# A change to a kernel

A Trainium2 kernel in Tile. Each change is traced through the code before it is run; then its result is given, and at the end why.

## The inputs

From the reference program:

~~~python
D_MODEL = 2048
BATCH = 1
SEQ = 256
DEPTH = 1
HEAD_DIM = 128
N_ATT_HEADS = D_MODEL // (2 * HEAD_DIM)
N_RET_HEADS = D_MODEL // (2 * HEAD_DIM)
D_ATT = N_ATT_HEADS * HEAD_DIM
D_RET = N_RET_HEADS * HEAD_DIM
D_MIX = D_ATT + D_RET
D_IN_PROJ = 3 * D_ATT + 4 * D_RET
DILATED_PATTERNS = ((128, 1), (512, 4), (2048, 16))
RET_CHUNK = 128
D_FF = -(-(8 * D_MODEL) // (3 * 256)) * 256
EPS = 1e-6
kernel_name = 'hybrid_dilated_attn_retention_block'
_drawn_inputs = setup_inputs
def setup_inputs(seed: int = 0) -> dict:
    key = jax.random.key(seed)
    ks = jax.random.split(key, 16)
    f32 = jnp.float32
    nrm = lambda k, shape, scale: jax.random.normal(k, shape, f32) * scale
    gain = lambda k, shape: 1.0 + 0.01 * jax.random.normal(k, shape, f32)
    base = np.log(-np.log(1.0 - 2.0 ** (-5.0 - np.arange(N_RET_HEADS)))).astype(np.float32)
    base = jnp.asarray(base)[None, :]
    return {
        'x': jax.random.normal(ks[0], (BATCH, SEQ, D_MODEL), f32),
        'norm_mix_w': gain(ks[1], (DEPTH, D_MODEL)),
        'w_in': nrm(ks[2], (DEPTH, D_MODEL, D_IN_PROJ), D_MODEL ** -0.5),
        'ret_decay_fwd': base + 0.05 * jax.random.normal(ks[3], (DEPTH, N_RET_HEADS), f32),
        'ret_decay_bwd': base + 0.05 * jax.random.normal(ks[4], (DEPTH, N_RET_HEADS), f32),
        'ret_norm_w': gain(ks[5], (DEPTH, D_RET)),
        'w_out': nrm(ks[6], (DEPTH, D_MIX, D_MODEL), D_MIX ** -0.5),
        'norm_ffn_w': gain(ks[7], (DEPTH, D_MODEL)),
        'w_gate': nrm(ks[8], (DEPTH, D_MODEL, D_FF), D_MODEL ** -0.5),
        'w_up': nrm(ks[9], (DEPTH, D_MODEL, D_FF), D_MODEL ** -0.5),
        'w_down': nrm(ks[10], (DEPTH, D_FF, D_MODEL), D_FF ** -0.5),
        'norm_final_w': gain(ks[11], (D_MODEL,)),
    }
def setup_inputs(seed=0):
    import zlib
    import numpy as np
    out = dict(_drawn_inputs(seed))
    spreads = {}
    factors = {'norm_mix_w': 5.845, 'ret_norm_w': 8.0, 'norm_ffn_w': 8.0, 'norm_final_w': 5.812}
    for name, (base, spread) in spreads.items():
        noise = np.random.default_rng([zlib.crc32(name.encode()), seed]).standard_normal(out[name].shape)
        drawn = base * np.exp(spread * noise) if base else spread * noise
        out[name] = __import__('jax').numpy.asarray(drawn.astype(out[name].dtype))
    for name, factor in factors.items():
        out[name] = (out[name] * factor).astype(out[name].dtype)
    return out
~~~

## The kernel

This version passes the check below. Lines that stand in the diff are not repeated here, as marked.

~~~python
import math
from contextlib import ExitStack
import concourse.bass as bass
import concourse.tile as tile
from concourse import mybir
from concourse._compat import with_exitstack
from concourse.masks import make_identity
F32 = mybir.dt.float32
F32R = mybir.dt.float32r
AF = mybir.ActivationFunctionType
ALU = mybir.AluOpType
AX = mybir.AxisListType
P = 128
D = 2048
S = 256
DH = 128
NH = 8
FF = 5632
EPS = 1e-6
KT = D // P
NB = 512
SCALE = DH ** -0.5
NEG = -1e30
GROUPS = ((0, 4, 4), (4, 8, 4), (8, 11, 2))
INPUT = (((0, 0), (1, 0)), ((2, 0), (2, 1)), ((0, 1), (1, 1)), ((3, 0), (4, 0)), ((5, 0), (6, 0)), ((3, 1), (4, 1)), ((5, 1), (6, 1)))
# ... lines 26 to 34 stand in the diff
    "short": "1a 5a H 2a C T 3a C 6a C 7a C M C 4a C C C",
    "final": "1a 5a 2a C 3a C 6a C 7a M C 4a K K K K Z",
}
def steps_of(kind):
    out, k = [], 4 * sum(w[0] == "1" for w in ORDERS[kind].split())
    for w in ORDERS[kind].split():
        if w in "CK":
            out.append((w, k))
            k += 1
        elif w[0].isdigit():
            out.append((int(w[0]), "ab".index(w[1])))
        else:
            out.append((w, 0))
    return out
def tiles_of(kind):
    out = []
    for what, n in steps_of(kind):
        if what in ("C", "K"):
            out.append(n)
        else:
            out += [(n, r, c) for r, c in {1: [(0, 0), (0, 1), (1, 1)], 2: [(1, 0)]}.get(what, [])]
    return out
def kinds_gu():
    out = []
    for lo, hi, _ in GROUPS:
        out.append(["gu_first" if fb == 0 else "main" for fb in range(lo, hi)])
    return out
def kinds_dn():
    return [["short", "final"] if s == 2 else ["main", "main"] for _, _, s in GROUPS]
@with_exitstack
def encoder_layer(ctx: ExitStack, tc: tile.TileContext, xT, x, gains, gain_f, decay, tab, bias, w_st, y):
    nc = tc.nc
    const = ctx.enter_context(tc.tile_pool(name="const", bufs=1))
    rawp = ctx.enter_context(tc.tile_pool(name="rawp", bufs=1))
    wsp = ctx.enter_context(tc.tile_pool(name="wsp", bufs=5))
    actp = ctx.enter_context(tc.tile_pool(name="actp", bufs=24))
    resp = ctx.enter_context(tc.tile_pool(name="resp", bufs=4))
    tmp = ctx.enter_context(tc.tile_pool(name="tmp", bufs=8))
    psm = ctx.enter_context(tc.tile_pool(name="banks", bufs=8, space=bass.MemoryType.PSUM))
    flat = "p f t -> p (f t)"
    def atile(name):
        return actp.tile([P, 2, 2, S], F32R, tag="act", name=name)
    def ttile(name):
        return tmp.tile([P, 2, S], F32, tag="tmp", name=name)
    def ps1(name):
        return psm.tile([P, 2 * S], F32, tag="psm", name=name)
    def halves(ps):
        return ps.rearrange("p (i t) -> p i t", i=2)
    zero = actp.tile([P, NB], F32R, tag="act", name="zero")
    nc.gpsimd.memset(zero.bitcast(F32), 0.0)
    nw = const.tile([P, 2 * KT + NH], F32, name="nw")
    nc.scalar.dma_start(nw, gains)
    ident = const.tile([P, P], F32, name="ident")
    make_identity(nc, ident)
    mean_h = const.tile([P, 1], F32, name="mean_h")
    nc.gpsimd.memset(mean_h, 1.0 / DH)
    mhalf = const.tile([P, 4], F32, name="mhalf")
    nc.gpsimd.memset(mhalf, -0.5)
    rates = const.tile([P, 2 * NH], F32, name="rates")
    r1 = const.tile([P, 2], F32, name="r1")
# ... lines 95 to 101 stand in the diff
            tc.add_manual_dep(
                ins, queue[ins.engine].name,
                mybir.DependencyInfo(mybir.DependencyClass.NoSync, mybir.DependencyReason.DATA), reason="stream",
            )
        queue[ins.engine] = ins
    def copy(out, src, func=AF.Copy, **kw):
        ch(nc.scalar.activation(out, src, func, **kw))
    def tt(out, x, y, op):
        ch(nc.vector.tensor_tensor(out, x, y, op=op))
    def stt(out, x, s, y, op0, op1):
        ch(nc.vector.scalar_tensor_tensor(out, x, s, y, op0=op0, op1=op1))
    def halved(to, src):
        copy(to[:, :, 0, :], src)
        tt(to[:, :, 1, :], src, to[:, :, 0, :].bitcast(F32), ALU.subtract)
    def weighed(to, src, w):
        for f in range(2):
            copy(to[:, f, 0, :], src[:, f, :], scale=w[:, f:f + 1])
            stt(to[:, f, 1, :], src[:, f, :], w[:, f:f + 1], to[:, f, 0, :].bitcast(F32), ALU.mult, ALU.subtract)
    def plus(out, other):
# ... lines 121 to 127 stand in the diff
        a = atile(f"sa_{name}")
        def add():
# ... lines 130 to 141 stand in the diff
    def factor(f, sums):
        ch(nc.vector.tensor_reduce(f, sums, axis=AX.X, op=ALU.add))
        ch(nc.vector.tensor_scalar(f, f, 1.0 / D, EPS, op0=ALU.mult, op1=ALU.add))
        ch(nc.gpsimd.tensor_tensor(f, f, mhalf[:, :f.shape[1]], op=ALU.pow))
# ... lines 146 to 155 stand in the diff
                    self.left[r] = self.left.get(r, 0) + (3 if what in ("C", "K") else 6)
                if what == "K":
                    for r in (4, 8):
                        self.left[r] += 3
            stream.extend((self, what, n) for what, n in self.steps)
        def bank(self, r):
# ... lines 162 to 172 stand in the diff
                    i, n = {2: (0, 0), 3: (0, 1), 4: (1, 0), 8: (1, 1)}[r]
                    self.end(self, i, n, self.banks[r])
                    self.left[r] = -1
        def quarter(self, src, q):
            f, i = divmod(q, 2)
            return [src[:, f, u, i * P:(i + 1) * P] for u in range(2)]
        def raw(self, home):
            return rawp.tile([P, 2, NB], F32, tag=f"raw{home}", name=f"raw{home}_{self.name}", bufs=homes[home])
        def load(self, home):
            raw = self.raw(home)
            nc.sync.dma_start(raw, next(tiles).rearrange("p (n c) -> p n c", c=NB))
            return raw
        def halve(self, raw):
            ws = wsp.tile([P, 2, 2, NB], F32R, tag="ws", name=f"ws_{self.name}")
            halved(ws, raw)
            return ws
        def prepare(self, what, m):
            if self.need:
                for p in ([m // 2] if what == "C" else [2 * m, 2 * m + 1]):
                    self.need(p)
            if what == "C" and self.fine:
                self.fine = False
                raw, src = self.raw("c"), next(tiles)
                ws = wsp.tile([P, 2, 2, NB], F32R, tag="ws", name=f"ws_{self.name}")
                for n in range(2):
                    nc.sync.dma_start(raw[:, n], src[:, n * NB:(n + 1) * NB])
                    copy(ws[:, n, 0], raw[:, n])
                    tt(ws[:, n, 1], raw[:, n], ws[:, n, 0].bitcast(F32), ALU.subtract)
                return ws
            if what == "C":
                return self.halve(self.load("c"))
            if what == "K":
                raw = self.load("c")
                out = []
                for n in range(2):
                    ws = actp.tile([P, 2, NB], F32R, tag="act", name=f"wl_{m}_{n}")
                    copy(ws[:, 0], raw[:, n])
                    tt(ws[:, 1], raw[:, n], ws[:, 0].bitcast(F32), ALU.subtract)
                    out.append(ws)
                return out
            if what == 1:
                r11, r12, r22 = (self.load(h) for h in ("c", "12", "22"))
                ws = self.halve(r11)
                t1 = self.raw("t")
                tt(t1, r11, r12, ALU.add)
                plus(r12, r22)
                for r, t in ((5, t1), (6, t1), (7, r12), (3, r22)):
                    self.raws[m, r] = t
                return ws
            if what == 2:
                self.raws[m, 2] = self.raws[m, 4] = self.load("22")
            ws = self.halve(self.raws[m, what])
            if what == 5:
                tt(self.raws[m, 5], self.raws[m, 5], self.raws[m, 3], ALU.add)
            elif what == 2:
# ... lines 228 to 257 stand in the diff
                self.hooks[what].pop(0)()
        def mid(self):
            b = self.banks
            p1, u, w, z = (ttile(f"part{n}_{self.name}").rearrange(flat) for n in range(4))
            self.share = {(0, 0): p1, (1, 0): u, (0, 1): w, (1, 1): z}
            v = ttile(f"v_{self.name}").rearrange(flat)
            copy(p1, b[1])
            tt(v, p1, b[6], ALU.subtract)
# ... lines 266 to 272 stand in the diff
            for (i, n), t in self.share.items():
                plus(ht[self.q + n][:, i], t)
    def turned(t, p, name):
        pt = halves(ps1(f"pt_{name}{p}"))
        for f in range(2):
            for i in range(2):
                ch(nc.tensor.transpose(pt[:, f, i * P:(i + 1) * P], t(i)[:, (2 * p + f) * P:(2 * p + f + 1) * P], ident))
        return pt
    def turn(t, name, dst, w=None, sums=None):
        for p in range(2):
            pt = turned(t, p, name)
# ... lines 284 to 302 stand in the diff
    def need(p):
        if n1[p] is not None:
            return
        t = ttile(f"x_{p}")
        w = nw[:, 2 * p:2 * p + 2]
        n1[p] = atile(f"n1_{p}")
        if p < 2:
            nc.sync.dma_start(t, xT[p])
# ... lines 311 to 335 stand in the diff
    def load_tables():
        nc.sync.dma_start(tabs, tab)
        nc.sync.dma_start(rates, decay.partition_broadcast(P))
        copy(rates, rates, AF.Exp)
    def scaled(block, *ns):
        for n in ns:
            for i in range(2):
                copy(block.share[i, n], block.share[i, n], scale=r1[:, i:i + 1])
    def values(block, n, dst, first):
        for i in range(2):
            v = actp.tile([P, 2, NB], F32R, tag="act", name=f"v{first}_{i}_{block.name}")
            t, r = block.share[i, n], r1[:, i:i + 1]
            copy(v[:, 0], t, scale=r)
            stt(v[:, 1], t, r, v[:, 0].bitcast(F32), ALU.mult, ALU.subtract)
            dst[i, first] = v
    def scores(q, k, f, name):
        ps = halves(ps1(f"ps_{name}"))
        for i in range(2):
            qh, ql = (q[:, f, u, i * P:(i + 1) * P] for u in range(2))
            for n, (a, b) in enumerate(((qh, k[:, f, 0, :]), (qh, k[:, f, 1, :]), (ql, k[:, f, 0, :]))):
                ch(nc.tensor.matmul(ps[:, i, :], a, b, start=n == 0, stop=n == 2))
        return ps
    def mix_values(v, j, pp, name):
        ps = halves(ps1(f"ps_{name}"))
        for f, p in enumerate(pp):
            c = (2 * j + f) % 4 * P
            for i in range(2):
                vh, vl = (v[i, j // 2][:, u, c:c + P] for u in range(2))
                for n, (a, b) in enumerate(((vh, p[:, i, 0, :]), (vh, p[:, i, 1, :]), (vl, p[:, i, 0, :]))):
# ... lines 365 to 377 stand in the diff
            for i in range(2):
                copy(s[f][:, i, :], s[f][:, i, :], AF.Exp, bias=st[f][:, i:i + 1], accum_out=st[f][:, 2 + i:3 + i])
        def norm(f):
            ch(nc.vector.reciprocal(st[f][:, 4:6], st[f][:, 2:4]))
# ... lines 382 to 457 stand in the diff
            for step, *args in steps:
                step(*args)
        return run
    prev = None
# ... lines 462 to 485 stand in the diff
    n2, n2_sums = [], []
    def load_residual(*js):
        for j in js:
            ht.append(resp.tile([P, 2, NB], F32, tag="res", name=f"ht{j}"))
            nc.sync.dma_start(ht[j], x[j])
    def square_ht(sums, q, i):
        square(ttile(f"q{q}_{i}").rearrange(flat), ht[q][:, i], accum_out=sums[:, i, q:q + 1])
    def end_out(block, i, n, bank):
        o = ht[block.q + n][:, i]
        tt(o, bank, o, ALU.add)
        later.append(lambda: square_ht(sums_h, block.q + n, i))
    def turn_n2(j):
        turn(lambda i: ht[j][:, i], f"n2_{j}", n2, nw[:, KT:2 * KT], n2_sums if j < 2 else None)
    for nb in range(2):
        if nb == 0:
            hooks = dict(into_out)
# ... lines 502 to 508 stand in the diff
            factor(r2, sums_h)
        for i in range(2):
            g = block.share[i, 0]
            copy(g, g, AF.Silu, scale=r2[:, i:i + 1])
        for i in range(2):
            g = block.share[i, 0]
            stt(g, block.share[i, 1], r2[:, i:i + 1], g, ALU.mult, ALU.mult)
    gl = []
    def load_gain():
        for i in range(2):
            t = actp.tile([P, 2, NB], F32, tag="act", name=f"gl{i}")
            nc.sync.dma_start(
                t, gain_f[i * 2 * NB:(i + 1) * 2 * NB].partition_broadcast(P).rearrange("p (n c) -> p n c", c=NB)
            )
            gl.append(t)
    def end_dn(block, i, n, bank):
        o = ht[block.q + n][:, i]
        tt(o, bank, o, ALU.add)
        block.ended += 1
        if not block.last:
            if block.ended == 4:
                block.add_parts()
            return
        if block.q == 0:
            later.append(lambda: square_ht(sums_y, n, i))
            later.append(lambda: tt(o, o, gl[0][:, n], ALU.mult))
            return
        square_ht(sums_y, block.q + n, i)
        if n == 1:
            f = facs[:, i:i + 1]
            factor(f, sums_y[:, i])
            for n in range(2):
                o = ht[n][:, i]
                copy(o, o, scale=f)
                nc.scalar.dma_start(y[i][:, n * NB:(n + 1) * NB], o)
                o = ht[2 + n][:, i]
                stt(o, o, f, gl[1][:, n], ALU.mult, ALU.mult)
                nc.sync.dma_start(y[i][:, (2 + n) * NB:(3 + n) * NB], o)
    for g, (lo, hi, s) in enumerate(GROUPS):
        h2, s2 = [], []
        hooks = {}
        for fb, kind in zip(range(lo, hi), kinds_gu()[g]):
            if fb == 0:
                hooks = {"T": [lambda: turn_n2(2), lambda: turn_n2(3)]}
            b = Block(f"gu{fb}", kind, n2, n2_sums, end_share, hooks)
            b.first = fb == 0
            def turn_h(b=b, h2=h2, s2=s2, keep=2 * (fb - lo) < s, fb=fb):
                turn(lambda i: b.share[i, 0], f"h2_{fb}", h2, sums=s2 if keep else None)
            hooks = {"H": [lambda b=b: gate(b)], "T": [turn_h]}
        last = g == len(GROUPS) - 1
        for nb, kind in enumerate(kinds_dn()[g]):
            if last and nb == 0:
                hooks["H"] = [lambda h=hooks["H"][0]: (h(), load_gain())]
            b = Block(f"d{g}_{nb}", kind, h2, s2, end_dn, hooks, "mid" if last else "end")
            b.q, b.last, b.ended = 2 * nb, last, 0
            hooks = {}
    work = [i for i, (_, what, _) in enumerate(stream) if what in ("C", "K") or isinstance(what, int)]
    ready, done = {}, 0
    for i, (b, what, m) in enumerate(stream):
        done += i in work
        for k in work[:done + AHEAD]:
            if k >= i and k not in ready:
                c, w, n = stream[k]
                ready[k] = c.prepare(w, n)
        if i == 0:
# ... lines 574 to 587 stand in the diff
    away = np.abs(t - s)
    count = (away <= 64).astype(np.int64) + (away % 4 == 0) + (away % 16 == 0)
    lnc = np.where(count > 0, np.log(np.maximum(count, 1)), NEG).astype(np.float32)
    full = np.stack([lnc - np.float32(2.0 ** -(h + 1)) * away.astype(np.float32) for h in range(NH)])
    return np.ascontiguousarray(full.reshape(NH, 2, P, S).transpose(0, 2, 1, 3))
def _tables(np):
    t = np.arange(S)[:, None]
    s = np.arange(S)[None, :]
    full = np.stack([-np.maximum(s - t, 0), -np.maximum(t - s, 0)]).astype(np.float32)
    return np.ascontiguousarray(full.reshape(2, 2, P, S).transpose(2, 0, 1, 3))
def kernel(**inputs):
    import numpy as np
    import concourse.bacc as bacc
    from concourse.bass_utils import run_bass_kernel_spmd as run
    def by_feature(w):
        return np.ascontiguousarray(w.reshape(-1, P).T)
    g = {k: np.asarray(v) for k, v in inputs.items()}
    w_st = []
    def stream(kind, w):
        for key in tiles_of(kind):
            if isinstance(key, tuple):
                m, r, c = key
                w_st.append(w[2 * m:2 * m + 2, r, :, c].transpose(1, 0, 2))
            else:
# ... lines 612 to 618 stand in the diff
    gate_up = np.stack([g[n][0].reshape(-1, 2, P, FF // NB, NB) for n in ("w_gate", "w_up")], 4)
    down = g["w_down"][0].reshape(-1, 2, P, 2, 2, NB)
    for (lo, hi, _), gus, dns in zip(GROUPS, kinds_gu(), kinds_dn()):
        for fb, kind in zip(range(lo, hi), gus):
            stream(kind, gate_up[:, :, :, fb])
        for nb, kind in enumerate(dns):
            stream(kind, down[2 * lo:2 * hi, :, :, nb])
    arrays = {
        "xT": np.ascontiguousarray(g["x"][0].T.reshape(KT // 2, 2, P, S).transpose(0, 2, 1, 3)),
        "x": np.ascontiguousarray(g["x"][0].reshape(2, P, 4, NB).transpose(2, 1, 0, 3)),
        "gains": np.concatenate([by_feature(g[n][0]) for n in ("norm_mix_w", "norm_ffn_w", "ret_norm_w")], 1),
        "gain_f": g["norm_final_w"],
        "decay": np.concatenate([g["ret_decay_fwd"][0], g["ret_decay_bwd"][0]]),
        "tab": _tables(np),
        "bias": _bias(np),
        "w_st": np.stack(w_st).reshape(-1, P, 2 * NB),
    }
    nc = bacc.Bacc("TRN2", target_bir_lowering=False, num_devices=1)
    args = [nc.dram_tensor(f"in_{k}", a.shape, F32, kind="ExternalInput").ap() for k, a in arrays.items()]
    out = nc.dram_tensor("out_y", (2, P, D), F32, kind="ExternalOutput").ap()
    with tile.TileContext(nc) as tc:
        encoder_layer(tc, *args, out)
    r = run(nc, [{f"in_{k}": a for k, a in arrays.items()}], core_ids=[0])
    return r.results[0]["out_y"].reshape(1, S, D)
~~~

## The check

Each version is built for the chip and then run in the instruction-level simulator with its race detector on. The run must end, and the outputs must be finite and agree with the reference within bounds. A version can fail by a data race, a semaphore race, a deadlock, NaN or inf, wrong values, a read of memory that it has not written, or a refusal by the build. The simulator fills memory that was never written with NaN and refuses most reads of bytes that still belong to an earlier tile. Tile gives a tile its slot at its first write; tiles of one tag take their slots in the order in which the code first writes them, while other ready work may be reordered; a deadlock over slots is found when the kernel is built.

## Change 1, to the kernel above

~~~diff
--- before.py
+++ after.py
@@ -26,9 +26,10 @@
 AHEAD = 3
 MAIN = "1a 5a H 2a C T 3a C 6a C 7a 1b C 4a 5b C 2b 6b C 7b M C C 3b 4b"
 ORDERS = {
-    "in0": "C C N C C N C C 1a 5a 2a C 3a C 6a C 7a M C C 4a C",
-    "in": "1a 5a H C 2a C T 3a C C T 6a C 7a M C C C 4a C C C C",
-    "out0": "1a 5a H 2a C T 3a C 6a C 7a M C C 4a C C C C C C C",
+    "in0": "C C C C N C C C C C C C C C C C C",
+    "in1": "1a 5a C 2a C 3a C H C T C T C 6a C 7a M C C 4a C C C",
+    "in": "1a 5a H C 2a C T 3a C T C 6a C 7a M C C C 4a C C C C",
+    "out0": "1a 5a H C 2a T C 6a 7a M C 3a C 4a C C C C C C C C",
     "out1": "1a 5a 2a C 3a C T 6a C 7a C M C 4a C T C C C C C C",
     "gu_first": "1a 5a 2a C T C C T C 3a 6a C 7a C 4a M C C C C C C",
     "main": MAIN,
@@ -95,7 +96,7 @@
     r2 = const.tile([P, 2], F32, name="r2")
     facs = const.tile([P, 2], F32, name="facs")
     sums_x, sums_h, sums_y = (const.tile([P, 2, 4], F32, name=f"sums_{n}") for n in "xhy")
-    queue, later, todo, stream = {}, [], [], []
+    queue, later, soon, slots, stream = {}, [], [], ([], []), []
     def ch(ins):
         ins = ins.ins
         if ins.engine in queue:
@@ -121,7 +122,7 @@
         if len(out.shape) == 3:
             out, other = (t.rearrange("p n c -> p (n c)") for t in (out, other))
         ch(nc.gpsimd.dma_start(out, other, accum_op=ALU.add))
-    def pair_sums(t, name, now=False):
+    def pair_sums(t, name):
         s = ttile(f"s_{name}")
         a11, a21, a12, a22 = (t[:, f, i * P:(i + 1) * P] for f in range(2) for i in range(2))
         s5, s2, s3, s4 = (s[:, f, i * P:(i + 1) * P] for f in range(2) for i in range(2))
@@ -130,12 +131,7 @@
             for out, p, q, op in ((s5, a22, a21, ALU.subtract), (s2, a11, s5, ALU.add),
                                   (s3, a11, a21, ALU.subtract), (s4, a12, s2, ALU.subtract)):
                 tt(out, p, q, op)
-        steps = [add, lambda: halved(a, s)]
-        if now:
-            for step in steps:
-                step()
-        else:
-            later.extend(steps)
+        later.extend([add, lambda: halved(a, s)])
         return a
     def square(out, src, func=AF.Square, **kw):
         copy(out, src, func, **kw)
@@ -146,10 +142,10 @@
     tiles = iter([w_st[i] for i in range(w_st.shape[0])])
     homes = {"c": 3, "22": 3, "12": 2, "t": 1}
     class Block:
-        def __init__(self, name, kind, a, sa, end, hooks=(), parts=None, rate=0, need=None):
+        def __init__(self, name, kind, a, sa, end, hooks=(), parts=None, need=None):
             self.name, self.a, self.sa, self.end, self.hooks = name, a, sa, end, {k: list(v) for k, v in dict(hooks).items()}
-            self.parts, self.rate, self.need, self.fine, self.mids = parts, rate, need, need is not None, False
-            self.banks, self.raws, self.begun, self.left, self.kept = {}, {}, set(), {}, []
+            self.parts, self.need, self.fine = parts, need, need is not None
+            self.banks, self.raws, self.begun, self.left, self.kept, self.share = {}, {}, set(), {}, [], {}
             self.steps = steps_of(kind)
             for what, n in self.steps:
                 for r in {"C": (2, 3, 4, 8), "K": (2, 3), "Z": ()}.get(what, (what,) if isinstance(what, int) else ()):
@@ -162,11 +158,13 @@
             if r not in self.banks:
                 self.banks[r] = ps1(f"p{r}_{self.name}")
             return self.banks[r]
-        def three(self, r, x, w):
-            for u, v in ((0, 0), (0, 1), (1, 0)):
-                self.left[r] -= 1
-                ch(nc.tensor.matmul(self.bank(r), x[u], w[v], start=r not in self.begun, stop=self.left[r] == 0))
-                self.begun.add(r)
+        def products(self, *rxw):
+            for pairs in (((0, 0), (1, 0)), ((0, 1),)):
+                for r, x, w in rxw:
+                    for u, v in pairs:
+                        self.left[r] -= 1
+                        ch(nc.tensor.matmul(self.bank(r), x[u], w[v], start=r not in self.begun, stop=self.left[r] == 0))
+                        self.begun.add(r)
         def done(self, *rs):
             for r in rs:
                 if self.left[r] == 0:
@@ -228,30 +226,32 @@
                 plus(self.raws[m, 2], self.raws[m, 6])
             return ws
         def classical(self, ws, k, i, n):
-            self.three((2, 3, 4, 8)[2 * i + n], self.quarter(self.a[k // 2], 2 * (k % 2) + i), ws[n])
+            return (2, 3, 4, 8)[2 * i + n], self.quarter(self.a[k // 2], 2 * (k % 2) + i), ws[n]
         def run(self, what, m, ws):
             if what == "M":
                 self.mid()
             elif what == "C":
-                for i in range(2):
-                    for n in range(2):
-                        self.classical([[ws[:, q, v] for v in range(2)] for q in range(2)], m, i, n)
+                ws = [[ws[:, q, v] for v in range(2)] for q in range(2)]
+                each = [self.classical(ws, m, i, n) for i in range(2) for n in range(2)]
+                if self.left[2] == 3:
+                    for one in each:
+                        self.products(one)
+                else:
+                    self.products(*each)
                 self.done(2, 3, 4, 8)
             elif what == "K":
                 self.kept.append((m, [[w[:, v] for v in range(2)] for w in ws]))
-                for n in range(2):
-                    self.classical(self.kept[-1][1], m, 0, n)
+                self.products(*(self.classical(self.kept[-1][1], m, 0, n) for n in range(2)))
                 self.done(2, 3)
             elif what == "Z":
                 for n in range(2):
                     for k, w in self.kept:
-                        self.classical(w, k, 1, n)
+                        self.products(self.classical(w, k, 1, n))
                     self.done((4, 8)[n])
             elif isinstance(what, int):
                 src, q = {1: (self.a, 0), 2: (self.a, 2), 3: (self.sa, 3), 4: (self.a, 3),
                           5: (self.sa, 0), 6: (self.sa, 1), 7: (self.sa, 2)}[what]
-                for u in range(2):
-                    self.three(what, self.quarter(src[2 * m + u], q), [ws[:, u, v] for v in range(2)])
+                self.products(*((what, self.quarter(src[2 * m + u], q), [ws[:, u, v] for v in range(2)]) for u in range(2)))
                 if what in (2, 3, 4):
                     self.done(what)
             elif self.hooks.get(what):
@@ -266,7 +266,6 @@
             stt(w, b[5], -1.0, v, ALU.mult, ALU.subtract)
             tt(u, b[7], v, ALU.add)
             tt(z, w, b[7], ALU.subtract)
-            self.mids = True
             if self.parts == "mid":
                 self.add_parts()
         def add_parts(self):
@@ -284,19 +283,22 @@
             a = atile(f"{name}_{p}")
             c = len(dst)
             dst.append(a)
-            if sums is not None:
-                o = ttile(f"o_{name}{p}")
+            if sums is None:
+                soon.append(lambda a=a, pt=pt, c=c: halved(a, pt) if w is None else weighed(a, pt, w[:, 2 * c:2 * c + 2]))
+                continue
+            o = ttile(f"o_{name}{p}")
+            def take(a=a, pt=pt, c=c, o=o):
                 if w is None:
                     copy(o, pt)
                 else:
                     for f in range(2):
                         copy(o[:, f], pt[:, f], scale=w[:, 2 * c + f:2 * c + f + 1])
                 halved(a, o)
-                sums.append(pair_sums(o, f"{name}_{p}"))
-            elif w is None:
-                halved(a, pt)
-            else:
-                weighed(a, pt, w[:, 2 * c:2 * c + 2])
+            soon.append(take)
+            sums.append(pair_sums(o, f"{name}_{p}"))
+    def end_take(block, i, n, bank):
+        block.share[i, n] = ttile(f"part{i}{n}_{block.name}").rearrange(flat)
+        copy(block.share[i, n], bank)
     def end_share(block, i, n, bank):
         tt(block.share[i, n], bank, block.share[i, n], ALU.add)
     n1, n1_sums = [None] * (KT // 2), [None] * 2
@@ -311,25 +313,22 @@
             for f in range(2):
                 copy(t[:, f], t[:, f], scale=w[:, f:f + 1])
             halved(n1[p], t)
-            n1_sums[p] = pair_sums(t, f"n1_{p}", now=True)
+            n1_sums[p] = pair_sums(t, f"n1_{p}")
         else:
             for f in range(2):
                 nc.sync.dma_start(t[:, f], xT[p][:, f])
             weighed(n1[p], t, w)
     def measure_x():
-        got = {}
+        got = []
         def fetch(q, i):
-            got[q, i] = ttile(f"xs{q}{i}").rearrange(flat)
-            ch(nc.gpsimd.dma_start(got[q, i], x[q][:, i]))
-        keys = [(q, i) for q in range(4) for i in range(2)]
-        for n in range(len(keys) + 1):
-            def step(n=n):
-                if n < len(keys):
-                    fetch(*keys[n])
-                if n:
-                    q, i = keys[n - 1]
-                    square(got[q, i], got[q, i], accum_out=sums_x[:, i, q:q + 1])
-            later.append(step)
+            got.append((q, i, ttile(f"xs{q}{i}").rearrange(flat)))
+            ch(nc.gpsimd.dma_start(got[-1][2], x[q][:, i]))
+        def take():
+            q, i, o = got.pop(0)
+            square(o, o, accum_out=sums_x[:, i, q:q + 1])
+        for n in range(10):
+            later.append(lambda n=n: (n < 8 and fetch(*divmod(n, 2)), n > 1 and take()))
+            later.append(lambda: None)
     q_a, k_a, q_r, k_r, v_a, v_r, g_r = [], [], [], [], {}, {}, []
     mixed, mixed_sums = [None] * (KT // 2), []
     tabs = resp.tile([P, 2, 2, S], F32, tag="res", name="tabs")
@@ -365,13 +364,14 @@
                     ch(nc.tensor.matmul(ps[:, f, :], a, b, start=i + n == 0, stop=i == 1 and n == 2))
         return ps
     def attention(j):
-        s, st, pp, o = [None] * 2, [None] * 2, [None] * 2, []
+        s, st, pp, ps, o = {}, {}, [None] * 2, {}, []
         def fetch(f):
             s[f] = ttile(f"s{2 * j + f}")
             ch(nc.gpsimd.dma_start(s[f], bias[2 * j + f]))
         def score(f):
-            ps = scores(q_a[j], k_a[j], f, f"sa{2 * j + f}")
-            stt(s[f], ps, SCALE, s[f], ALU.mult, ALU.add)
+            ps[f] = scores(q_a[j], k_a[j], f, f"sa{2 * j + f}")
+        def top(f):
+            stt(s[f], ps[f], SCALE, s[f], ALU.mult, ALU.add)
             st[f] = tmp.tile([P, 6], F32, tag="st", name=f"st{2 * j + f}", bufs=4)
             ch(nc.vector.tensor_reduce(st[f][:, 0:2], s[f], axis=AX.X, op=ALU.max, negate=True))
         def expo(f):
@@ -382,76 +382,97 @@
             for i in range(2):
                 ch(nc.vector.tensor_scalar(s[f][:, i, :], s[f][:, i, :], st[f][:, 4 + i:5 + i], None, op0=ALU.mult))
         def turn_p(f):
-            pt = halves(ps1(f"pt{2 * j + f}"))
+            ps[f] = halves(ps1(f"pt{2 * j + f}"))
             for i in range(2):
                 for u in range(2):
-                    ch(nc.tensor.transpose(pt[:, i, u * P:(u + 1) * P], s[f][:, u, i * P:(i + 1) * P], ident))
+                    ch(nc.tensor.transpose(ps[f][:, i, u * P:(u + 1) * P], s[f][:, u, i * P:(i + 1) * P], ident))
+        def parts(f):
             pp[f] = atile(f"p{2 * j + f}")
-            halved(pp[f], pt)
+            halved(pp[f], ps[f])
         def mix():
-            ps = mix_values(v_a, j, pp, f"oa{j}")
+            ps[2] = mix_values(v_a, j, pp, f"oa{j}")
+        def take():
             o.append(ttile(f"om{j}"))
-            copy(o[0], ps)
-        def close():
+            copy(o[0], ps[2])
             mixed[j] = atile(f"ma{j}")
             halved(mixed[j], o[0])
             if j < 2:
                 mixed_sums.append(pair_sums(o[0], f"ma{j}"))
-        for step in (fetch, score, expo, norm, turn_p):
-            for f in range(2):
-                todo.append(lambda step=step, f=f: step(f))
-        todo.extend([mix, close])
+        return [([(fetch, 0), (fetch, 1)], []), ([], []), ([], [(score, 0)]), ([(top, 0)], [(score, 1)]), ([(expo, 0), (top, 1)], []),
+                ([(norm, 0), (expo, 1)], []), ([(norm, 1)], [(turn_p, 0)]), ([(parts, 0)], [(turn_p, 1)]),
+                ([(parts, 1)], []), ([], [(mix,)]), ([(take,)], [])]
     kept = {}
     def retention_scores(j):
-        d = [None] * 2
+        d, ps = [None] * 2, [None] * 2
         kept[j] = [None] * 2
         def decays(f):
             h = 2 * j + f
             d[f] = ttile(f"d{h}")
             copy(d[f], tabs[:, 0], scale=rates[:, h:h + 1])
             stt(d[f], tabs[:, 1], rates[:, NH + h:NH + h + 1], d[f], ALU.mult, ALU.add)
+        def expo(f):
+            copy(d[f], d[f], AF.Exp)
         def score(f):
-            copy(d[f], d[f], AF.Exp)
-            ps = scores(k_r[j], q_r[j], f, f"sr{2 * j + f}")
-            stt(d[f], ps, SCALE, d[f], ALU.mult, ALU.mult)
+            ps[f] = scores(k_r[j], q_r[j], f, f"sr{2 * j + f}")
+        def weigh(f):
+            stt(d[f], ps[f], SCALE, d[f], ALU.mult, ALU.mult)
         def parts(f):
             kept[j][f] = atile(f"r{2 * j + f}")
             halved(kept[j][f], d[f])
-        for step in (decays, score, parts):
-            for f in range(2):
-                todo.append(lambda step=step, f=f: step(f))
+        return [([(decays, 0)], []), ([(expo, 0), (decays, 1)], [(score, 0)]), ([(weigh, 0), (expo, 1)], [(score, 1)]),
+                ([(parts, 0), (weigh, 1)], []), ([(parts, 1)], [])]
     def retention_mix(j):
         t = {}
         def mix():
-            ps = mix_values(v_r, j, kept[j], f"or{j}")
+            t["ps"] = mix_values(v_r, j, kept[j], f"or{j}")
+        def take():
             t["o"], sq = ttile(f"ort{j}"), ttile(f"orq{j}")
-            copy(t["o"], ps)
-            square(sq, ps)
+            copy(t["o"], t["ps"])
+            square(sq, t["ps"])
             t["sq"] = sq.rearrange(flat)
         def measure():
-            pm = ps1(f"pm_r{j}")
+            t["pm"] = ps1(f"pm_r{j}")
             for n in range(4):
-                ch(nc.tensor.matmul(pm[:, n:n + 1], t["sq"][:, n * P:(n + 1) * P], mean_h, start=True, stop=True))
+                ch(nc.tensor.matmul(t["pm"][:, n:n + 1], t["sq"][:, n * P:(n + 1) * P], mean_h, start=True, stop=True))
+        def root():
             t["c"] = tmp.tile([P, 4], F32, tag="ms", name=f"ms_r{j}", bufs=2)
-            ch(nc.vector.tensor_scalar(t["c"], pm[:, :4], EPS, None, op0=ALU.add))
+            ch(nc.vector.tensor_scalar(t["c"], t["pm"][:, :4], EPS, None, op0=ALU.add))
             ch(nc.gpsimd.tensor_tensor(t["c"], t["c"], mhalf, op=ALU.pow))
         def spread():
-            pr = ps1(f"pr_r{j}")
+            t["pr"] = ps1(f"pr_r{j}")
             for n in range(4):
-                ch(nc.tensor.transpose(pr[:, n * P:(n + 1) * P], t["c"][:, n:n + 1].to_broadcast([P, P]), ident))
+                ch(nc.tensor.transpose(t["pr"][:, n * P:(n + 1) * P], t["c"][:, n:n + 1].to_broadcast([P, P]), ident))
+        def weigh():
             o = t["o"]
-            tt(o, o, halves(pr), ALU.mult)
+            tt(o, o, halves(t["pr"]), ALU.mult)
             for f in range(2):
                 w = nw[:, 2 * KT + 2 * j + f:2 * KT + 2 * j + f + 1]
                 stt(o[:, f], o[:, f], w, g_r[j][:, f], ALU.mult, ALU.mult)
         def close():
             mixed[NH // 2 + j] = atile(f"mr{j}")
             halved(mixed[NH // 2 + j], t["o"])
-        todo.extend([mix, measure, spread, close])
+        return [([], [(mix,)]), ([(take,)], []), ([], [(measure,)]), ([(root,)], []), ([], [(spread,)]), ([(weigh,)], []), ([(close,)], [])]
+    def side_by_side(line, apart, *chains):
+        for n in range(max(apart * k + len(c) for k, c in enumerate(chains))):
+            here = [c[n - apart * k] for k, c in enumerate(chains) if 0 <= n - apart * k < len(c)]
+            slots[line].append(tuple([step for c in here for step in c[e]] for e in range(2)))
+    def slot(line, open_banks):
+        if not line:
+            return
+        own, pe = line[0]
+        while own:
+            step, *args = own.pop(0)
+            step(*args)
+        if pe and not open_banks:
+            return
+        for step, *args in pe:
+            step(*args)
+        line.pop(0)
     def gates(block, half):
         g = resp.tile([P, 2, 2, S], F32, tag="res", name=f"g{half}")
         for p in range(2):
-            copy(g[:, p], turned(lambda i: block.share[i, 1], p, f"g{half}"), AF.Silu)
+            pt = turned(lambda i: block.share[i, 1], p, f"g{half}")
+            soon.append(lambda p=p, pt=pt: copy(g[:, p], pt, AF.Silu))
             g_r.append(g[:, p])
     def many(*steps):
         def run():
@@ -462,24 +483,27 @@
     for b, sections in enumerate(INPUT + ((None, None),)):
         hooks = {}
         if b == 0:
-            hooks = {"N": [many((need, 0), (measure_x,)), many((need, 1), (load_tables,))]}
+            hooks = {"N": [measure_x]}
         else:
             (sec, half), (sec2, _) = INPUT[b - 1]
             first = [(factor, r1, sums_x)] if b == 1 else []
             if sec in (0, 3):
                 q, k = (q_a, k_a) if sec == 0 else (q_r, k_r)
-                more = [(attention, 2), (attention, 3)] if b == 3 else []
-                more = [(retention_scores, 2 * half), (retention_scores, 2 * half + 1)] if sec == 3 else more
+                more = {1: [], 3: [(side_by_side, 0, 5, attention(2), attention(3))],
+                        4: [(side_by_side, 1, 3, retention_scores(0), retention_scores(1))],
+                        6: [(side_by_side, 1, 3, retention_scores(2), retention_scores(3))]}[b]
                 hooks = {"H": [many(*first, (scaled, prev, 0, 1))],
                          "T": [many((turn, lambda i, c=prev: c.share[i, 0], f"q{b}", q)),
                                many((turn, lambda i, c=prev: c.share[i, 1], f"k{b}", k), *more)]}
             elif sec == 2:
-                hooks = {"H": [many((values, prev, 0, v_a, 0), (values, prev, 1, v_a, 1), (attention, 0), (attention, 1))]}
+                hooks = {"H": [many((load_tables,), (later.append, lambda c=prev: values(c, 0, v_a, 0)),
+                                    (later.append, lambda c=prev: values(c, 1, v_a, 1)),
+                                    (side_by_side, 0, 5, attention(0), attention(1)))]}
             else:
-                hooks = {"H": [many((values, prev, 0, v_r, half), (scaled, prev, 1))],
-                         "T": [many((gates, prev, half), (retention_mix, 2 * half), (retention_mix, 2 * half + 1))]}
+                hooks = {"H": [many((scaled, prev, 1), (later.append, lambda c=prev, h=half: values(c, 0, v_r, h)))],
+                         "T": [many((gates, prev, half), (side_by_side, 1, 1, retention_mix(2 * half), retention_mix(2 * half + 1)))]}
         if sections[0] is not None:
-            prev = Block(f"in{b}", "in" if b else "in0", n1, n1_sums, end_share, hooks, rate=3 if b == 3 else 2,
+            prev = Block(f"in{b}", {0: "in0", 1: "in1"}.get(b, "in"), n1, n1_sums, end_share if b else end_take, hooks,
                          need=None if b else need)
     into_out = hooks
     ht = []
@@ -502,7 +526,7 @@
             hooks["H"] = [many((hooks["H"][0],), (load_residual, 0, 1))]
         else:
             hooks = {"T": [many((turn_n2, 0), (load_residual, 2, 3)), many((turn_n2, 1))]}
-        b = Block(f"o{nb}", f"out{nb}", mixed, mixed_sums, end_out, hooks, parts="mid", rate=3)
+        b = Block(f"o{nb}", f"out{nb}", mixed, mixed_sums, end_out, hooks, parts="mid")
         b.q = 2 * nb
     def gate(block):
         if block.first:
@@ -574,14 +598,20 @@
             for n in range(8):
                 ch(nc.tensor.matmul(b.bank(2), zero[:, :P], zero, start=n == 0, stop=False))
             b.begun.add(2)
+        due, soon[:] = soon[:], []
         b.run(what, m, ready.get(i))
-        if i in work:
-            if later:
-                later.pop(0)()
-            for _ in range(b.rate if b.mids else 0):
-                if todo:
-                    todo.pop(0)()
-    assert not later and not todo
+        if i not in work:
+            soon[:0] = due
+            continue
+        for step in due:
+            step()
+        if later:
+            later.pop(0)()
+        if what == "C" or b.share:
+            coming = [w for c, w, _ in stream[i + 1:i + 5] if c is b]
+            for line in slots:
+                slot(line, 6 not in coming and "M" not in coming)
+    assert not later and not soon and not any(slots)
 def _bias(np):
     t = np.arange(S)[:, None]
     s = np.arange(S)[None, :]
@@ -612,7 +642,7 @@
                 w_st.append(w[key // 2, key % 2])
     w_in = g["w_in"][0].reshape(-1, 2, P, 7, 2, NB)
     for b, sections in enumerate(INPUT):
-        stream("in" if b else "in0", np.stack([w_in[:, :, :, sec, half] for sec, half in sections], 3))
+        stream({0: "in0", 1: "in1"}.get(b, "in"), np.stack([w_in[:, :, :, sec, half] for sec, half in sections], 3))
     out = g["w_out"][0].reshape(-1, 2, P, 2, 2, NB)
     for nb in range(2):
         stream(f"out{nb}", out[:, :, :, nb])
~~~

### Trace

1. Hunks in order.
- ORDERS: "in0" becomes 16 C with one N; new "in1"; "in" and "out0" reordered; touches the weight stream, banks, hook times.
- `todo` replaced by `soon` and `slots`.
- `pair_sums` always defers to `later`.
- Block: `share` starts `{}`; `products` reorders matmuls; `mids` and `rate` go.
- `turn`: PSUM evacuation moved into `soon`; new `end_take`.
- `measure_x`: 20 `later` entries; tag "tmp".
- attention and retention split into slot chains; `side_by_side`, `slot`.
- `gates`: Silu via `soon`.
- Hooks: `load_tables` moved to b == 2; `values` deferred.
- Main loop: `due`, slot advance, final assert.
- Host: stream kind "in1".

2. Tile counts. "in0": no 1a, so k starts at 0; 4 + 12 = 16 C, k 0..15. "in1": k starts at 4; C after 5a, 2a, 3a, H, T, T, 6a (7), two after M, three after 4a: 12. "in": 1,1,1,1,1,3,4 = 12, counting one C each after H, 2a, 3a, T, 6a. "out0": 1,1,1,1,8 = 12. Host and kernel use the same dict of kinds. `prepare` for "C" calls `self.need(m // 2)`, so n1[0..7] are all written in block in0.

3. `products`. Pairs (0,0),(1,0),(0,1) are the same three as before; `start` is the first matmul per bank, `stop` at `left == 0`. Banks 2, 3, 4, 8 are separate PSUM tiles, so the interleaving opens no second group in one bank. `end_take` makes four "tmp" tiles at C15 and fills `share`.

4. Stream indices. in0 has 17 steps (0..16, N at 4); in1 starts at 17: 1a17, 5a18, C19, 2a20, C21, 3a22, C23, H24, C25, T26, C27, T28. With AHEAD 3, i=0 prepares C0..C3: `need(0)`, `need(1)`, 4 `later` entries, popped at i=0..3. N adds 20, popped at i=5..16 (12) and i=17..23 (7), leaving only the last `lambda: None`. The last `take` (n=9, entry 18) runs at i=23, before `factor(r1, sums_x)` at H24. That order holds with no step to spare.

5. Tag "tmp" during in0, 8 slots. Are the xs tiles too many? At most three live, plus x_p and s_n1; each is released by its square. The four part tiles live to T26/T28. About 4 + 3 + 1; each xs release depends only on an earlier square, so no cycle shows.

6. `soon` timing. `due` is taken before `b.run`; a hook step puts `due` back, a work step runs it. In every order each T is followed by a work step before the data is used. For "main": T at `C T 3a`; `turn_h` appends `a`, written after 3a. For the last gu block the T falls in the down block: "main" `1a 5a H 2a C T 3a`. 3a reads `sa[0], sa[1]`, made by earlier blocks; the first C uses k=8, `a[4]`, from the third gu block. `a[6], a[7]` are written after 3a and read by C k=12.., later. "short": k from 4, C k=4,5 before and after T use `a[2]`; `a[4]` at k=8 is well after. `pair_sums` in `later` pops after `due`, so `o` is written before `add`.

7. gu_first: `1a 5a 2a C T C C T C 3a`. k=4 uses n2[2] (turn_n2(1)); first T makes n2[4], n2[5]; k=5,6,7 use n2[2], n2[3]; k=8 comes after 4a. Closed by position.

8. Slot line 0, attention. `values` for b == 2 sits in `later`. In block in2 ("in"): H, C (pops values 0), 2a (values 1), provided `later` is empty; `mix` comes far later. attention(0,1) with offset 5 gives 16 slots. Slots advance on C, or on any work step once `b.share` is set at M; PE parts wait while 6 or M is within four steps. In in2 after H: C(slot 0), C after 2a (slot 1), C after 3a: coming holds 6a, slot 2 has pe, held; C after T held; C after 6a held (M coming). After M: 3 C, 4a, 4 C = 8 advances, slots 2..9. Slot 9 is mix(0). Left: 10..15.

9. In in3: H, C: coming 2a C T 3a, open, slot 10. C after 2a: coming T 3a C T, open, slot 11. Slot 12 has turn_p(1) of attention(1), held until after M; 8 advances: 12..15, then 4 slots of attention(2,3) (0..3). in4: 2 early (4, 5); slot 6 has pe, held; after M 8 more, 6..13. in5: slots 14, 15. Done before out0.

10. Line 1. retention_scores(0,1): 8 slots added at the second T of in4. C after T: slot 0; slot 1 own runs, pe held; after M 8 advances finish slots 1..7. `rates` was loaded at in2. retention_mix(0,1) at the T of in5: 8 slots. Slot 0 has pe, held until after M, then 8 advances finish it. `g_r` Silu is in `soon`, run before. Scores(2,3) in in6 finish likewise.

11. retention_mix(2,3) in out0: `1a 5a H C 2a T C 6a 7a M C 3a C 4a C...`. T adds 8 slots. C (k=5): 6a coming, held. After M: C k=6 slot 0, 3a slot 1, k=7 slot 2, 4a slot 3, k=8 slot 4, k=9 slot 5, k=10 slot 6 (close of j=2, `mixed[6]`), k=11 slot 7 (`mixed[7]`). k=12 reads `a[6]`, k=14 `a[7]`: both written. `mixed_sums` come from attention 0 and 1. In `mid`, 3a after M is allowed since `mid` reads banks 1, 5, 6, 7 only. Values: H defers `values(c, 0, v_r, h)` to the next C, before mix. 3a is prepared three work steps ahead from `raws[m,3]`, while 5a's `tt` on it came earlier; home "22" has 3 slots and holds r22 and the 2/4 load.

12. PSUM, 8 banks. In "in" before M a block holds 1, 5, 2, 3, 4, 8, then 6, 7: all eight at M. Held scores: in3, slot 10 runs take(0), norm(0) and no pe; slot 11 runs turn_p(0), one bank, read by parts(0) in slot 12's own part at the C after 3a. First T adds two pt banks: 6 + 1 + 2 = 9. Order on PE: turn_p at the C, then T's pt0 (8th), pt1 needs a ninth. The turn_p bank is freed only by parts(0), written after the C following 3a; pt0's `halved` is in `soon`, run after 3a's matmuls. Is pt0 freed? Its ScalarE and VectorE reads depend only on pt0's transposes, and `ch` chains per engine, so they can run while pt1 waits. Do earlier ACT or DVE instructions wait on PE work behind pt1? At T's iteration `prepare` halves into "ws" (5 slots, at most current plus three ahead, four live), needing only earlier steps. After 3a: `due` runs first. No cycle; pt1 gets pt0's bank.

13. In in4 slot 5 has no pe, slot 3's score(1) bank is read by top(1) in slot 4. In out0 at T: banks 1, 5, 2, 3, 4, 8 plus two pt = 8; freed after the next C, before 6a. Tag "act", 24 slots: n1 8, sums 2, q/k/v, pp, kept, mixed; around in6: 10 + mixed 4 + sums 2 + kept 4 + q,k 4 = 24 at peak is tight; kept[0,1] are released in in5, mixed[4,5] added, v_r two: 10 + 6 + 2 + 2 + 4 = 24 before kept[2]. v_r[.,0] is released after in5's mix, giving 22; kept[2] takes 2 and frees q_r[2], k_r[2] after scores; kept[3] 2 after its scores free two more. It fits.

14. Weighing. No read before write, count or bank fault follows. The riskiest new access is the ninth PSUM tile at in3's first T, closed by `soon`'s `halved(a, pt)` depending only on pt0. Slot pressure on "tmp" and "act" leaves a possible deadlock. The forecast is a pass.

Verdict before the run: it passes the check (chance of passing: 66 in 100).

### Result

The version deadlocked.

~~~text
DeadlockException: Deadlock detected!
Tile raw12_o0_2924 (needed by I-2925, InstDMACopy from kernel.py::181) is waiting for a slot of tag 'raw12' of pool 'rawp' (bufs=2); all of that tag's slots are held by raw12_in5_2094, raw12_in6_2516.
Tile raw22_in6_2592 (needed by I-2593, InstDMACopy from kernel.py::181) is waiting for a slot of tag 'raw22' of pool 'rawp' (bufs=3); all of that tag's slots are held by raw22_in5_2096, raw22_in5_2179, raw22_in6_2518.
Tile om2_2073 (needed by I-2074, InstActivation from kernel.py::109) is waiting for a slot of tag 'tmp' of pool 'tmp' (bufs=8); all of that tag's slots are held by d2_2010, d3_2046, part0_in4_1898, part1_in4_1899, part2_in4_1900, part3_in4_1901, s6_1770, s7_1772.
Tile rawc_in5_2244 (needed by I-2245, InstDMACopy from kernel.py::181) is waiting for a slot of tag 'rawc' of pool 'rawp' (bufs=3); all of that tag's slots are held by rawc_in5_2092, rawc_in5_2155, rawc_in5_2192.
If the tiles on a line above must be live at the same time, raise bufs= for their tag or give some of them another tag.
  line 669, in kernel: with tile.TileContext(nc) as tc:
~~~

## Trying a fix

The `tmp` line is the root: `om2` needs a ninth slot beside four `in4` parts, `s6`, `s7`, `d2`, `d3`. After M in `in4`, the advances are C, C, C, 4a, C, C, C, C. `side_by_side(..., 3, ...)` writes `d2` at the third and `d3` at the fourth. The fifth calls `take` for `om2`; only the sixth emits `parts(0)` for `d2` and `turn_p(0)` for `s6`. ScalarE is chained by `ch`, so those releases cannot overtake `om2`. The raw-tile waits follow from the blocked stream. The line for `b == 4` sets this meeting. A repair has to put `d3` behind `om2`. Distance 4 does that, finishes nine slots on the eighth advance and costs no memory. The same distance in `in6` meets no attention chain, so it stays.

~~~diff
--- before.py
+++ after.py
@@ -491,5 +491,5 @@
                 q, k = (q_a, k_a) if sec == 0 else (q_r, k_r)
                 more = {1: [], 3: [(side_by_side, 0, 5, attention(2), attention(3))],
-                        4: [(side_by_side, 1, 3, retention_scores(0), retention_scores(1))],
+                        4: [(side_by_side, 1, 4, retention_scores(0), retention_scores(1))],
                         6: [(side_by_side, 1, 3, retention_scores(2), retention_scores(3))]}[b]
                 hooks = {"H": [many(*first, (scaled, prev, 0, 1))],
~~~

At `om2` the tag holds four parts, `s6`, `s7` and `d2`, so `om2` takes the eighth slot. Its own `halved` releases it before `d3` in code order. `kept[1]` is complete by the end of `in4`. The risk is tag `act`: 23 tiles there, and the deferred `values` in `in5` asks for two more, the last waiting for the attention mix on TensorE. That mix needs neither new tile. A later hidden slot fault remains possible; a pass is likely. Chance of passing: 75 in 100.

The patched version passed the check.

The pass confirms that distance 4 clears the deadlock and that no later slot fault was hidden; the patched version was not run on a chip. It cures the fault and gives up one slot of overlap between the two score chains of `in4`. "ScalarE is chained by `ch`" is not enough for `s6`: `turn_p(0)` needs `norm(0)`, which is on VectorE behind the subtraction in `halved` that reads `om2`. "A repair has to put `d3` behind `om2`" is false: removing another holder would serve.

## Why change 1 failed

Tile gives a slot at a tile's first write, in code order for one tag, and `ch` ties the instructions passed to it on each engine to that order. A holder whose last reader comes behind the waiting write, on such a chain or through the data it needs, cannot be released while that write waits. When every slot is held in this way, the build deadlocks; the code and the message bear this out. Before the change, the single `todo` queue ran `turn_p` of a pair before its own output tile and before the next `fetch`.

On a chip. The build stops while the instructions are being ordered, so no program exists and nothing reaches a chip.

The trace in hindsight. No step counted tag "tmp" after block in0. Step 5 is titled "Tag "tmp" during in0, 8 slots", step 12 sums PSUM, step 13 sums "act", and step 14 leaves "Slot pressure on "tmp" and "act" leaves a possible deadlock" untested. The in0 count cannot stand for later blocks, where two slot lines and `mid` share the tag.

The positions needed were already there. Step 9 has in4 "after M 8 more, 6..13", and step 10 has line 1 resuming at slot 1 (its slots 1..7 take seven of the eight advances). Laid side by side, with a live count at each advance, they give the ninth tile. The question step 12 asked of pt1, whether a release sits behind the waiting instruction on a `ch` chain, would have shown no free path. The patched version changes just that alignment.

Step 7 has a slip that does not bear on the fault: in "gu_first" k=8 is the C after 6a, not after 4a; n2[4] is still written before it. Step 12 has another: at a hook step such as T `done` does not grow, so `prepare` is not called and nothing is halved into "ws" there.

To carry over. When a change interleaves formerly sequential chains of work that draw on one pool tag, list that tag's live tiles at each new allocation in every block where the chains overlap. Where the count passes `bufs`, check whether any holder's last reader can run ahead of the waiting write, given the per-engine ordering edges and the data that reader needs.
